# A change to a kernel

A Trainium2 kernel in Tile. Each change is traced through the code before it is run; then its result is given, and at the end why.

## The inputs

From the reference program:

~~~python
D_MODEL = 1024
BATCH = 1
SEQ = 1024
DEPTH = 1
D_MIX = D_MODEL
D_HYENA = D_MIX // 2
D_ATTN = D_MIX - D_HYENA
HEAD_DIM = 64
N_Q_HEADS = D_ATTN // HEAD_DIM
N_KV_HEADS = N_Q_HEADS // 4
GQA_GROUP = N_Q_HEADS // N_KV_HEADS
WINDOW = 128
BLOCK = 128
ROPE_THETA = 10000.0
HYENA_ORDER = 2
SHORT_CONV = 3
FILTER_EMB = 33
FILTER_HIDDEN = 64
N_DIRS = 2
DECAY_TARGET = 1e-2
FAST_DECAY_PCT = 0.3
SLOW_DECAY_PCT = 1.5
EPS = 1e-6
N_HY_PROJ = (HYENA_ORDER + 1) * D_HYENA
D_KV = N_KV_HEADS * HEAD_DIM
D_IN = N_HY_PROJ + D_HYENA + D_ATTN + 2 * D_KV + D_ATTN
kernel_name = "hymba_hyena_swa_hybrid_encoder"
F32 = jnp.float32
_drawn_inputs = setup_inputs
def setup_inputs(seed: int = 0) -> dict:
    key = jax.random.key(seed)
    ks = jax.random.split(key, 24)
    nrm = lambda k, shape, s: jax.random.normal(k, shape, F32) * s
    return {
        'x': nrm(ks[0], (BATCH, SEQ, D_MODEL), 1.0),
        'norm_g': 1.0 + nrm(ks[1], (DEPTH, D_MODEL), 0.02),
        'w_in': nrm(ks[2], (DEPTH, D_MODEL, D_IN), D_MODEL ** -0.5),
        'conv_w': nrm(ks[3], (DEPTH, SHORT_CONV, N_HY_PROJ), SHORT_CONV ** -0.5),
        'conv_b': nrm(ks[4], (DEPTH, N_HY_PROJ), 0.01),
        'filt_w1': nrm(ks[5], (DEPTH, FILTER_EMB, FILTER_HIDDEN), FILTER_EMB ** -0.5),
        'filt_b1': nrm(ks[6], (DEPTH, FILTER_HIDDEN), 0.1),
        'filt_w2': nrm(ks[7], (DEPTH, FILTER_HIDDEN, FILTER_HIDDEN), FILTER_HIDDEN ** -0.5),
        'filt_b2': nrm(ks[8], (DEPTH, FILTER_HIDDEN), 0.1),
        'filt_w3': nrm(ks[9], (DEPTH, FILTER_HIDDEN, FILTER_HIDDEN), FILTER_HIDDEN ** -0.5),
        'filt_b3': nrm(ks[10], (DEPTH, FILTER_HIDDEN), 0.1),
        'filt_w4': nrm(ks[11], (DEPTH, FILTER_HIDDEN, HYENA_ORDER * N_DIRS * D_HYENA), FILTER_HIDDEN ** -0.5),
        'filt_sin_freq': 1.0 + nrm(ks[12], (DEPTH, FILTER_HIDDEN), 0.02),
        'hyena_bias': nrm(ks[13], (DEPTH, HYENA_ORDER, D_HYENA), 1.0),
        'q_norm_g': 1.0 + nrm(ks[14], (DEPTH, HEAD_DIM), 0.02),
        'k_norm_g': 1.0 + nrm(ks[15], (DEPTH, HEAD_DIM), 0.02),
        'attn_sink': nrm(ks[16], (DEPTH, N_Q_HEADS), 0.5),
        'hy_out_norm_g': 1.0 + nrm(ks[17], (DEPTH, D_HYENA), 0.02),
        'attn_out_norm_g': 1.0 + nrm(ks[18], (DEPTH, D_ATTN), 0.02),
        'w_out': nrm(ks[19], (DEPTH, D_MIX, D_MODEL), D_MIX ** -0.5),
    }
def setup_inputs(seed=0):
    import zlib
    import numpy as np
    out = dict(_drawn_inputs(seed))
    spreads = {}
    factors = {'filt_sin_freq': 4.912,
     'q_norm_g': 8.0,
     'k_norm_g': 8.0,
     'attn_sink': 8.0,
     'hy_out_norm_g': 35.867,
     'attn_out_norm_g': 34.316,
     'conv_b': 4.243}
    for name, (base, spread) in spreads.items():
        noise = np.random.default_rng([zlib.crc32(name.encode()), seed]).standard_normal(out[name].shape)
        drawn = base * np.exp(spread * noise) if base else spread * noise
        out[name] = __import__('jax').numpy.asarray(drawn.astype(out[name].dtype))
    for name, factor in factors.items():
        out[name] = (out[name] * factor).astype(out[name].dtype)
    return out
~~~

## The kernel

This version passes the check below.

~~~python
import math
from contextlib import ExitStack
import numpy as np
import concourse.bass as bass
import concourse.tile as tile
from concourse import mybir
F32 = mybir.dt.float32
F32R = mybir.dt.float32r
BF16 = mybir.dt.bfloat16
I32 = mybir.dt.int32
AF = mybir.ActivationFunctionType
ALU = mybir.AluOpType
AX = mybir.AxisListType
PSUM = bass.MemoryType.PSUM
DRAM = bass.MemoryType.DRAM
P = 128
S = 1024
DM = 1024
R8 = 8
CH = 128
NEG = -1.0e30
EPS = 1e-6
NG, NF, NM, NT = 3, 3, 2, 1
PREP, LAG = 1, 10
XL, WR, SHARE0 = 2, 2, 6
SHARE = (1.1, 1.1, 1.1, 1.1)
RT = math.sqrt(0.5)
TWO_PI_A = 6.28125
TWO_PI_B = 2.0 * math.pi - 6.28125
MAGIC = 12582912.0
def view(ap, off, dims):
    return bass.AP(
        tensor=ap.tensor, offset=ap.offset + off, ap=[list(ap.ap[0])] + [list(d) for d in dims]
    )
class Kernel:
    def __init__(self, tc, a, out, dbg=None):
        self.tc, self.nc, self.a, self.out = tc, tc.nc, a, out
        self.dbg = dbg or {}
        self.n = 0
    def dump(self, name, ap):
        if name in self.dbg:
            self.nc.sync.dma_start(self.dbg[name], ap)
    def nm(self, s):
        self.n += 1
        return f"{s}_{self.n}"
    def rsqrt(self, pool, ssq, n, inv_n, steps=None):
        nc = self.nc
        v = pool.tile([P, n], F32, tag=f"rsv{n}", name=self.nm("rsv"))
        vh = pool.tile([P, n], F32, tag=f"rsh{n}", name=self.nm("rsh"))
        t = pool.tile([P, n], F32, tag=f"rst{n}", name=self.nm("rst"))
        y = pool.tile([P, n], F32, tag=f"rsy{n}", name=self.nm("rsy"))
        V = nc.vector
        ops = [
            lambda: V.tensor_scalar(out=v, in0=ssq, scalar1=inv_n, scalar2=EPS, op0=ALU.mult, op1=ALU.add),
            lambda: V.tensor_scalar(
                out=vh, in0=ssq, scalar1=-0.5 * inv_n, scalar2=-0.5 * EPS, op0=ALU.mult, op1=ALU.add
            ),
            lambda: V.tensor_scalar(
                out=y.bitcast(I32), in0=v.bitcast(I32), scalar1=-0.5, scalar2=float(0x5F3759DF),
                op0=ALU.mult, op1=ALU.add,
            ),
        ]
        if n == 1:
            newton = [lambda: V.tensor_scalar(out=t, in0=y, scalar1=y, scalar2=vh, op0=ALU.mult, op1=ALU.mult)]
        else:
            newton = [
                lambda: V.tensor_tensor(out=t, in0=y, in1=y, op=ALU.mult),
                lambda: V.tensor_tensor(out=t, in0=t, in1=vh, op=ALU.mult),
            ]
        newton.append(lambda: V.scalar_tensor_tensor(out=y, in0=t, scalar=1.5, in1=y, op0=ALU.add, op1=ALU.mult))
        ops += 3 * newton
        if steps is None:
            for f in ops:
                f()
        else:
            steps += ops
        return y
    def constants(self, cp):
        nc, a = self.nc, self.a
        self.ident = cp.tile([P, P], F32, name="ident")
        nc.sync.dma_start(self.ident, a["ident"])
        self.identr = cp.tile([P, P], F32R, name="identr")
        nc.scalar.copy(self.identr, self.ident)
        self.identb = cp.tile([P, P], BF16, name="identb")
        nc.scalar.copy(self.identb, self.ident)
        self.conv_w = cp.tile([P, 12, 3], F32, name="conv_w")
        nc.sync.dma_start(self.conv_w, a["conv_w"])
        self.conv_b = cp.tile([P, 12], F32, name="conv_b")
        nc.sync.dma_start(self.conv_b, a["conv_b"])
        self.gn = cp.tile([P, 8], F32, name="gn")
        nc.sync.dma_start(self.gn, a["out_g"])
        self.gx = cp.tile([P, 8], F32, name="gx")
        nc.scalar.dma_start(self.gx, a["norm_g"])
        self.ones = cp.tile([P, P], F32, name="ones")
        nc.vector.memset(self.ones, 1.0)
        self.zssq = cp.tile([P, 4, 8], F32, name="zssq")
    def load_x(self, xp):
        self.xt = []
        for h in range(2):
            xt = xp.tile([P, 8, 512], F32, tag="x", name=self.nm("x"), bufs=2)
            for k in range(0, 8, 2):
                self.nc.sync.dma_start(xt[:, k : k + 2], self.a["x_t"][h][:, k : k + 2])
            self.xt.append(xt)
    def prepare_x(self, h, xp, ps):
        nc = self.nc
        V = nc.vector
        xt = self.xt[h]
        acc = xp.tile([P, 512], F32, tag="xa", name=self.nm("xa"))
        for k in range(8):
            sq = xp.tile([P, 512], F32, tag="xsq", name=self.nm("xsq"), bufs=3)
            if k == 0:
                nc.scalar.activation(acc, xt[:, k], AF.Square)
            else:
                nc.scalar.activation(sq, xt[:, k], AF.Square)
                V.tensor_tensor(out=acc, in0=acc, in1=sq, op=ALU.add)
        pt = ps.tile([P, 4, 2], F32, tag="g", name=self.nm("xss"))
        for t in range(4):
            nc.tensor.matmul(
                pt[:, t, 0:1], acc[:, t * P : (t + 1) * P], self.ones[:, 0:1], start=True, stop=True
            )
        rstd = self.rsqrt(xp, pt[:, :, 0:1].rearrange("p a b -> p (a b)"), 4, 1.0 / DM)
        row = ps.tile([P, 512], F32, tag="g", name=self.nm("xr"))
        for t in range(4):
            dg = xp.tile([P, P], F32, tag="dg", name=self.nm("dg"), bufs=2)
            V.tensor_scalar(out=dg, in0=self.ident, scalar1=rstd[:, t : t + 1], scalar2=None, op0=ALU.mult)
            nc.tensor.matmul(row[:, t * P : (t + 1) * P], self.ones, dg, start=True, stop=True)
        sl = slice(512 * h, 512 * h + 512)
        for k in range(8):
            V.scalar_tensor_tensor(
                out=xt[:, k], in0=xt[:, k], scalar=self.gx[:, k : k + 1], in1=row, op0=ALU.mult, op1=ALU.mult
            )
            hi = self.h_hi[:, k, sl]
            nc.scalar.copy(hi, xt[:, k])
            e = nc.gpsimd if k % XL == XL - 1 else V
            e.tensor_tensor(out=self.h_lo[:, k, sl], in0=xt[:, k], in1=hi.bitcast(F32), op=ALU.subtract)
    def project(self, ct, evac):
        nc = self.nc
        raw = self.wp.tile([P, 8, P], F32, tag="wraw", name=self.nm("wraw"))
        nc.sync.dma_start(raw, self.a["w_in"][ct])
        hi = self.wp.tile([P, 8, P], F32R, tag="whi", name=self.nm("whi"))
        lo = self.wp.tile([P, 8, P], F32R, tag="wlo", name=self.nm("wlo"))
        nc.scalar.copy(hi, raw)
        self.wlo_engine.tensor_tensor(out=lo, in0=raw, in1=hi.bitcast(F32), op=ALU.subtract)
        for h in range(2):
            pt = self.pj.tile([P, 512], F32, tag="proj", name=self.nm("proj"))
            sl = slice(512 * h, 512 * h + 512)
            for k in range(8):
                nc.tensor.matmul(pt, hi[:, k], self.h_hi[:, k, sl], start=k == 0, stop=False)
                nc.tensor.matmul(pt, hi[:, k], self.h_lo[:, k, sl], start=False, stop=False)
                nc.tensor.matmul(pt, lo[:, k], self.h_hi[:, k, sl], start=False, stop=k == 7)
            evac(h, pt)
            yield 5.2
    def hyena_tile(self, n, s, sp, ps):
        nc = self.nc
        ct = 4 * n + s
        raw = sp.tile([P, S], F32, tag="raw", name=self.nm("hraw"))
        sc = sp.tile([P, S], F32, tag="sc", name=self.nm("hsc"))
        def evac(h, pt):
            nc.scalar.copy(raw[:, 512 * h : 512 * h + 512], pt)
        yield from self.project(ct, evac)
        w = self.conv_w
        nc.gpsimd.tensor_scalar(
            out=sc, in0=raw, scalar1=w[:, ct, 1:2], scalar2=self.conv_b[:, ct : ct + 1],
            op0=ALU.mult, op1=ALU.add,
        )
        for o, i, j in ((slice(1, S), slice(0, S - 1), 0), (slice(0, S - 1), slice(1, S), 2)):
            nc.vector.scalar_tensor_tensor(
                out=sc[:, o], in0=raw[:, i], scalar=w[:, ct, j : j + 1], in1=sc[:, o],
                op0=ALU.mult, op1=ALU.add,
            )
        taps = sc.rearrange("p (b a) -> p a b", a=8)
        u = raw.rearrange("p (a c) -> p a c", a=8)
        for h in range(2):
            pt = ps.tile([P, 4, P], F32, tag="g", name=self.nm("uT"))
            for k in range(4):
                t = 4 * h + k
                nc.tensor.transpose(pt[:, k, :], taps[:, t], self.ident)
            nc.scalar.copy(u[:, 4 * h : 4 * h + 4, :], pt)
        nc.sync.dma_start(self.hy[n, s], u)
    def gate_tile(self, c, sp):
        nc = self.nc
        raw = sp.tile([P, S], F32, tag="raw", name=self.nm("graw"))
        def evac(h, pt):
            nc.scalar.activation(raw[:, 512 * h : 512 * h + 512], pt, AF.Silu)
        yield from self.project((12 if c < 4 else 18) + c, evac)
        nc.scalar.mul(raw, raw, self.gn[:, c : c + 1])
        nc.sync.dma_start(self.gt[:, c], raw)
    def rope_table(self, qk, ap):
        nc, a = self.nc, self.a
        gq = ap.tile([P, 2, 64], F32, tag="gq", name=self.nm("gq"), bufs=2)
        nc.scalar.dma_start(gq, a["qk_g"][qk].partition_broadcast(P))
        tab = ap.tile([P, 2, 8, 64], F32, tag="tab", name=self.nm("tab"), bufs=2)
        nc.scalar.dma_start(tab, a["rope"])
        for cs in range(2):
            nc.vector.tensor_tensor(
                out=tab[:, cs], in0=tab[:, cs], in1=view(gq[:, cs], 0, [[0, 8], [1, 64]]), op=ALU.mult
            )
        return tab
    def pair_weights(self, p, ap):
        nc = self.nc
        hi = ap.tile([P, 2, 8, P], F32R, tag="phi", name=self.nm("phi"))
        lo = ap.tile([P, 2, 8, P], F32R, tag="plo", name=self.nm("plo"))
        for c in range(2):
            raw = self.wp.tile([P, 8, P], F32, tag="wraw", name=self.nm("praw"))
            nc.sync.dma_start(raw, self.a["w_in"][16 + 2 * p + c])
            nc.scalar.copy(hi[:, c], raw)
            self.wlo_engine.tensor_tensor(out=lo[:, c], in0=raw, in1=hi[:, c].bitcast(F32), op=ALU.subtract)
        return hi, lo
    def qkv_half(self, p, w, tab, half, sp, ap):
        nc = self.nc
        V = nc.vector
        hi, lo = w
        raw = sp.tile([P, S], F32, tag="raw", name=self.nm("qraw"))
        for n in range(2):
            pt = self.pj.tile([P, 2, 2, P], F32, tag="proj", name=self.nm("qkv"))
            for b in range(2):
                j = 4 * half + 2 * n + b
                tok = slice(j * P, (j + 1) * P)
                for k in range(8):
                    hh, hl = self.h_hi[:, k, tok], self.h_lo[:, k, tok]
                    nc.tensor.matmul(pt[:, b], hh, hi[:, :, k], start=k == 0, stop=False)
                    nc.tensor.matmul(pt[:, b], hh, lo[:, :, k], start=False, stop=False)
                    nc.tensor.matmul(pt[:, b], hl, hi[:, :, k], start=False, stop=k == 7)
            nc.scalar.copy(raw[:, 512 * n : 512 * n + 512], pt.rearrange("p a b c -> p (a b c)"))
            yield 5.2
        nh = 4 if p < 2 else 2
        x = raw.rearrange("p (j h d) -> p j h d", j=4, h=4)[:, :, 0:nh]
        m = sp.tile([P, S], F32, tag="sc", name=self.nm("qm"))
        m = view(m, 0, [[nh * 64, 4], [64, nh], [1, 64]])
        nc.scalar.activation(m, x, AF.Square)
        ssq = ap.tile([P, 4 * nh], F32, tag=f"qssq{nh}", name=self.nm("qssq"))
        V.tensor_reduce(out=ssq, in_=view(m, 0, [[64, 4 * nh], [1, 64]]), axis=AX.X, op=ALU.add)
        r = self.rsqrt(ap, ssq, 4 * nh, 1.0 / 64)
        if p < 2:
            V.tensor_scalar(out=r, in0=r, scalar1=0.125, scalar2=None, op0=ALU.mult)
        V.tensor_tensor(out=x, in0=x, in1=view(r[:], 0, [[nh, 4], [1, nh], [0, 64]]), op=ALU.mult)
        tab = tab[:, :, 4 * half : 4 * half + 4]
        for d in range(2):
            V.tensor_tensor(
                out=m[:, :, :, 32 * d : 32 * d + 32], in0=x[:, :, :, 32 - 32 * d : 64 - 32 * d],
                in1=view(tab[:, 1], 32 * d, [[64, 4], [0, nh], [1, 32]]), op=ALU.mult,
            )
        V.tensor_tensor(out=x, in0=x, in1=view(tab[:, 0], 0, [[64, 4], [0, nh], [1, 64]]), op=ALU.mult)
        V.tensor_tensor(out=x, in0=x, in1=m, op=ALU.add)
        dst = self.qd[4 * half : 4 * half + 4, :, 256 * p : 256 * p + 256].rearrange("j r c -> r j c")
        nc.sync.dma_start(dst, raw.rearrange("p (j c) -> p j c", j=4))
        yield 0.0
    def filter_mlp(self, mp, keep, ps):
        nc, a = self.nc, self.a
        zT = mp.tile([66, 512], F32, name="zT")
        nc.scalar.dma_start(zT, a["zT"])
        w1 = mp.tile([66, P], F32, name="w1")
        w23 = mp.tile([P, 2, P], F32, name="w23")
        nc.vector.memset(w1, 0.0)
        nc.vector.memset(w23, 0.0)
        fb = mp.tile([P, 4], F32, name="fb")
        for h in range(2):
            r = slice(64 * h, 64 * h + 64)
            nc.scalar.dma_start(w1[33 * h : 33 * h + 33, r], a["filt_w1"])
            nc.scalar.dma_start(w23[r, 0, r], a["filt_w2"])
            nc.scalar.dma_start(w23[r, 1, r], a["filt_w3"])
            nc.scalar.dma_start(fb[r, :], a["filt_b"])
        V = nc.vector
        h = None
        for l in range(3):
            pt = ps.tile([P, 512], F32, tag="g", name=self.nm("mlp"))
            if l == 0:
                nc.tensor.matmul(pt, w1, zT, start=True, stop=True)
            else:
                nc.tensor.matmul(pt, w23[:, l - 1, :], h, start=True, stop=True)
            y = mp.tile([P, 512], F32, tag="my", name=self.nm("my"))
            k = mp.tile([P, 512], F32, tag="mk", name=self.nm("mk"))
            V.tensor_scalar(
                out=y, in0=pt, scalar1=fb[:, l : l + 1], scalar2=fb[:, 3:4], op0=ALU.add, op1=ALU.mult
            )
            V.tensor_scalar(
                out=k, in0=y, scalar1=1.0 / (2.0 * math.pi), scalar2=MAGIC, op0=ALU.mult, op1=ALU.add
            )
            V.tensor_scalar(out=k, in0=k, scalar1=-MAGIC, scalar2=None, op0=ALU.add)
            V.scalar_tensor_tensor(out=y, in0=k, scalar=-TWO_PI_A, in1=y, op0=ALU.mult, op1=ALU.add)
            V.scalar_tensor_tensor(out=y, in0=k, scalar=-TWO_PI_B, in1=y, op0=ALU.mult, op1=ALU.add)
            V.tensor_scalar(
                out=y, in0=y, scalar1=3.1415925, scalar2=-3.1415925, op0=ALU.min, op1=ALU.max
            )
            h = mp.tile([P, 512], F32, tag="mh", name=self.nm("mh"), bufs=2)
            nc.scalar.activation(h, y, AF.Sin)
        hh = keep.tile([P, S], F32R, name="hh")
        hl = keep.tile([64, S], F32R, name="hl")
        self.hh, self.hl = hh, hl
        for n in range(2):
            cols, src = slice(512 * n, 512 * n + 512), h[64 * n : 64 * n + 64]
            for k in range(2):
                nc.scalar.copy(hh[64 * k : 64 * k + 64, cols], src)
            own = hh[64 * n : 64 * n + 64, cols]
            V.tensor_tensor(out=hl[:, cols], in0=src, in1=own.bitcast(F32), op=ALU.subtract)
        self.h3 = h
    def filter_weights(self, mp, keep, ps):
        nc, a = self.nc, self.a
        V = nc.vector
        h = self.h3
        w4 = mp.tile([64, 2, 2, 4, CH], F32, name="w4")
        nc.scalar.dma_start(w4, a["filt_w4"].rearrange("h (o d s c) -> h o d s c", o=2, d=2, s=4))
        wd = mp.tile([64, 2, 4, 2, CH], F32, name="wd")
        for o in range(2):
            for d, op in ((0, ALU.add), (1, ALU.subtract)):
                V.tensor_tensor(out=wd[:, o, :, d, :], in0=w4[:, o, 0], in1=w4[:, o, 1], op=op)
        self.wf = keep.tile([P, 2, 4, 2, CH], F32R, name="wf")
        nc.scalar.copy(self.wf[0:64], wd)
        V.tensor_tensor(out=self.wf[64:128], in0=wd, in1=self.wf[0:64].bitcast(F32), op=ALU.subtract)
        self.e0 = keep.tile([33, 512], F32, name="e0")
        hb = mp.tile([1, 2, 512], F32, name="hb")
        nc.scalar.dma_start(hb, a["hyena_bias"])
        for o in range(2):
            pt = ps.tile([1, 512], F32, tag="g", name=self.nm("e0p"))
            nc.tensor.matmul(pt, h[0:64, 0:1], w4[0:64, o, 0].rearrange("p s c -> p (s c)"), start=True, stop=True)
            V.tensor_tensor(out=self.e0[32 * o : 32 * o + 1], in0=pt, in1=hb[:, o], op=ALU.add)
    def filter_spectrum(self, o, s, fp, ps):
        nc = self.nc
        V = nc.vector
        ADD, SUB = ALU.add, ALU.subtract
        dec = fp.tile([P, 8, CH], F32, tag="dec", name=self.nm("dec"), bufs=1)
        nc.sync.dma_start(dec, self.a["decay"][s])
        eo = fp.tile([P, 8, 2, CH], F32, tag="eo", name=self.nm("eo"), bufs=1)
        wf = self.wf[:, o, s].rearrange("p e c -> p (e c)")
        for t in range(0, 8, 2):
            pt = ps.tile([P, 2, 2, CH], F32, tag="f", name=self.nm("gen"))
            for k in range(2):
                pf = pt[:, k].rearrange("p e c -> p (e c)")
                cols = slice((t + k) * P, (t + k + 1) * P)
                nc.tensor.matmul(pf, self.hh[:, cols], wf, start=True, stop=False)
                nc.tensor.matmul(pf, self.hl[:, cols], wf[0:64], start=False, stop=True)
            V.tensor_tensor(
                out=eo[:, t : t + 2], in0=pt, in1=view(dec[:, t], 0, [[CH, 2], [0, 2], [1, CH]]), op=ALU.mult
            )
            yield 1.1
        V.tensor_copy(eo[0:1, 0, 0, :], self.e0[32 * o : 32 * o + 1, s * CH : (s + 1) * CH])
        pos, neg = self.d, self.dn
        def dft(out, terms):
            for n, (m, t, e) in enumerate(terms):
                nc.tensor.matmul(out, m, eo[:, t, e], start=n == 0, stop=n == len(terms) - 1)
        def x_part(out, t):
            if t in (0, 4):
                dft(out[:, 0], [(pos[:, t, 0], t, 0)])
                dft(out[:, 1], [(pos[:, t, 1], t, 1)])
            else:
                dft(out[:, 0], [(pos[:, t, 0], t, 0), (pos[:, 8 - t, 0], 8 - t, 0)])
                dft(out[:, 1], [(pos[:, t, 1], t, 1), (pos[:, 8 - t, 1], 8 - t, 1)])
        def y_part(out, t):
            dft(out[:, 0], [(pos[:, t, 1], t, 0), (neg[:, 2 + t, :], 8 - t, 0)])
            dft(out[:, 1], [(neg[:, t - 1, :], t, 1), (pos[:, 8 - t, 0], 8 - t, 1)])
        def bank(a, b):
            pt = ps.tile([P, 2, 2, CH], F32, tag="f", name=self.nm("dft"))
            for k, (f, t) in enumerate((a, b)):
                f(pt[:, k], t)
            return pt
        def tmp(tag, n=2):
            return fp.tile([P, n, 2, CH], F32, tag=tag, name=self.nm(tag), bufs=1)
        def copied(pt):
            t = fp.tile([P, 2, 2, CH], F32, tag="c0", name=self.nm("fc"), bufs=2)
            nc.scalar.copy(t, pt)
            return t
        def tt(out, x, y, op):
            V.tensor_tensor(out=out, in0=x, in1=y, op=op)
        kt = fp.tile([P, 8, 2, CH], F32, tag="kt", name=self.nm("kt"), bufs=1)
        def two(q, r):
            return view(kt[:], q * 2 * CH, [[(r - q) * 2 * CH, 2], [1, 2 * CH]])
        flat = [[1, 2 * CH]]
        tq = tmp("t")
        x04 = copied(bank((x_part, 0), (x_part, 4)))
        tt(tq[:, 0], x04[:, 0], x04[:, 1], ADD)
        tt(tq[:, 1], x04[:, 0], x04[:, 1], SUB)
        xy2 = bank((x_part, 2), (y_part, 2))
        gh = fp.tile([P, 2, 2, 2, CH], F32, tag="b4", name=self.nm("gh"))
        tt(gh[:, 0], tq, xy2, ADD)
        tt(gh[:, 1], tq, xy2, SUB)
        yield 2.4
        xy1 = copied(bank((x_part, 1), (y_part, 1)))
        xy3 = bank((x_part, 3), (y_part, 3))
        uv = fp.tile([P, 2, 2, 2, CH], F32, tag="b4", name=self.nm("uv"))
        tt(uv[:, 0], xy1, xy3, ADD)
        tt(uv[:, 1], xy1, xy3, SUB)
        yield 1.4
        W = 2 * CH
        g01 = view(gh[:], 0, [[2 * W, 2]] + flat)
        h01 = view(gh[:], W, [[2 * W, 2]] + flat)
        uv0 = view(uv[:], 0, [[3 * W, 2]] + flat)
        tt(two(0, 2), g01, uv0, ADD)
        tt(two(4, 6), g01, uv0, SUB)
        uw = tmp("t")
        tt(uw[:, 0], uv[:, 1, 0], uv[:, 0, 1], ADD)
        tt(uw[:, 1], uv[:, 1, 0], uv[:, 0, 1], SUB)
        uwf = view(uw[:], 0, [[W, 2]] + flat)
        for q, r, c in ((1, 7, RT), (5, 3, -RT)):
            V.scalar_tensor_tensor(out=two(q, r), in0=uwf, scalar=c, in1=h01, op0=ALU.mult, op1=ADD)
        yield 3.2
        return kt
    def butterfly(self, s, d, out, inverse, bp):
        V = self.nc.vector
        ADD, SUB = ALU.add, ALU.subtract
        ef = bp.tile([P, 2, 2, 2, CH], F32, tag="b4", name=self.nm("ef"))
        ml = bp.tile([P, 2, 2, 2, CH], F32, tag="b4", name=self.nm("ml"))
        V.tensor_tensor(out=ef[:, 0], in0=s[:, 0:2], in1=s[:, 2:4], op=ADD)
        V.tensor_tensor(out=ef[:, 1], in0=s[:, 0:2], in1=s[:, 2:4], op=SUB)
        V.tensor_tensor(out=ml[:, 0], in0=d[:, 0:2], in1=d[:, 2:4, ::-1], op=ADD)
        V.tensor_tensor(out=ml[:, 1], in0=d[:, 0:2], in1=d[:, 2:4, ::-1], op=SUB)
        def dst(q0, c0, q1, c1):
            if inverse:
                q0, q1 = (8 - q0) % 8, (8 - q1) % 8
            o0, o1 = (2 * q0 + c0) * CH, (2 * q1 + c1) * CH
            return view(out[:], o0, [[o1 - o0, 2], [1, CH]])
        e0, f0, e1, f1 = ef[:, 0, 0], ef[:, 0, 1], ef[:, 1, 0], ef[:, 1, 1]
        ap_, mp_, am, mm = ml[:, 0, 0], ml[:, 0, 1], ml[:, 1, 0], ml[:, 1, 1]
        V.tensor_tensor(out=dst(0, 0, 0, 1), in0=e0, in1=f0, op=ADD)
        V.tensor_tensor(out=dst(4, 0, 4, 1), in0=e0, in1=f0, op=SUB)
        V.tensor_tensor(out=dst(2, 0, 6, 1), in0=e1, in1=f1[:, ::-1], op=ADD)
        V.tensor_tensor(out=dst(6, 0, 2, 1), in0=e1, in1=f1[:, ::-1], op=SUB)
        gp = bp.tile([P, 2, CH], F32, tag="gp", name=self.nm("gp"), bufs=1)
        gm = bp.tile([P, 2, CH], F32, tag="gm", name=self.nm("gm"), bufs=1)
        V.tensor_tensor(out=gp, in0=mp_, in1=mm[:, ::-1], op=ADD)
        V.tensor_tensor(out=gm, in0=mm, in1=mp_[:, ::-1], op=SUB)
        for o, c, x, y in (
            (dst(1, 0, 7, 1), RT, gp, ap_),
            (dst(5, 0, 3, 1), -RT, gp, ap_),
            (dst(7, 0, 1, 1), RT, gm, am),
            (dst(3, 0, 5, 1), -RT, gm, am),
        ):
            V.scalar_tensor_tensor(out=o, in0=x, scalar=c, in1=y, op0=ALU.mult, op1=ADD)
    def long_conv(self, kt, u, gate, out, bp, ps):
        nc = self.nc
        V = nc.vector
        ADD, SUB, MUL = ALU.add, ALU.subtract, ALU.mult
        def dft(t):
            pt = ps.tile([P, 2, 2, CH], F32, tag="f", name=self.nm("fw"))
            for k in range(2):
                for c in range(2):
                    nc.tensor.matmul(pt[:, k, c], self.d[:, t + k, c], u[:, t + k], start=True, stop=True)
            return pt
        sm = bp.tile([P, 4, 2, CH], F32, tag="b4", name=self.nm("sm"))
        df = bp.tile([P, 4, 2, CH], F32, tag="b4", name=self.nm("df"))
        for t in (0, 2):
            p0 = dft(t)
            c0 = bp.tile([P, 2, 2, CH], F32, tag="c0", name=self.nm("c0"), bufs=2)
            nc.scalar.copy(c0, p0)
            p4 = dft(t + 4)
            V.tensor_tensor(out=sm[:, t : t + 2], in0=c0, in1=p4, op=ADD)
            V.tensor_tensor(out=df[:, t : t + 2], in0=c0, in1=p4, op=SUB)
            yield 1.3
        x = bp.tile([P, 8, 2, CH], F32, tag="x", name=self.nm("X"))
        self.butterfly(sm, df, x, False, bp)
        yield 5.5
        y = bp.tile([P, 8, 2, CH], F32, tag="eo", name=self.nm("Y"), bufs=1)
        def spread(c):
            return view(kt[:], c * CH, [[2 * CH, 8], [0, 2], [1, CH]])
        V.tensor_tensor(out=y, in0=x, in1=spread(1), op=MUL)
        V.tensor_tensor(out=x, in0=x, in1=spread(0), op=MUL)
        yield 4.4
        V.tensor_tensor(out=x[:, :, 0], in0=x[:, :, 0], in1=y[:, :, 1], op=SUB)
        V.tensor_tensor(out=x[:, :, 1], in0=x[:, :, 1], in1=y[:, :, 0], op=ADD)
        sm = bp.tile([P, 4, 2, CH], F32, tag="b4", name=self.nm("ism"))
        df = bp.tile([P, 4, 2, CH], F32, tag="b4", name=self.nm("idf"))
        V.tensor_tensor(out=sm, in0=x[:, 0:4], in1=x[:, 4:8], op=ADD)
        V.tensor_tensor(out=df, in0=x[:, 0:4], in1=x[:, 4:8], op=SUB)
        yield 4.4
        v = bp.tile([P, 8, 2, CH], F32, tag="x", name=self.nm("V"))
        self.butterfly(sm, df, v, True, bp)
        yield 5.5
        for t in (0, 4):
            pt = ps.tile([P, 4, CH], F32, tag="f", name=self.nm("inv"))
            for k in range(4):
                for c in range(2):
                    nc.tensor.matmul(pt[:, k], self.di[:, t + k, c], v[:, t + k, c], start=c == 0, stop=c == 1)
            V.tensor_tensor(out=out[:, t : t + 4], in0=pt, in1=gate[:, t : t + 4], op=MUL)
            yield 0.6
    def hyena_quarter(self, s, bp, ps):
        nc = self.nc
        kt = self.kt
        def rows(tag, bufs):
            return bp.tile([P, 8, CH], F32, tag=tag, name=self.nm(tag), bufs=bufs)
        u, g1, g2 = rows("u", 2), rows("g", 2), rows("g", 2)
        for n, t in enumerate((u, g1, g2)):
            nc.sync.dma_start(t, self.hy[n, s])
        z = rows("u", 2)
        yield from self.long_conv(kt, u, g1, z, bp, ps)
        kt = yield from self.filter_spectrum(1, s, bp, ps)
        z2 = rows("u", 2)
        yield from self.long_conv(kt, z, g2, z2, bp, ps)
        for t in range(8):
            sq = bp.tile([P, 2, CH], F32, tag="gp", name=self.nm("zsq"), bufs=1)[:, 0]
            nc.scalar.activation(sq, z2[:, t], AF.Square, accum_out=self.zssq[:, s, t : t + 1])
        nc.sync.dma_start(self.zd[s], z2)
        if s < 3:
            self.kt = yield from self.filter_spectrum(0, s + 1, bp, ps)
    def attention_setup(self, ap):
        nc, a = self.nc, self.a
        V = nc.vector
        self.mask3 = ap.tile([P, 3, P], F32, name="mask3", bufs=1)
        nc.scalar.dma_start(self.mask3, a["mask_max"])
        mt = ap.tile([P, 3, P], F32, tag="mj", name="mt", bufs=1)
        nc.scalar.dma_start(mt[:, 0:2], a["mask_t"])
        self.mtb = ap.tile([P, 2, P], BF16, name="mtb", bufs=1)
        nc.scalar.copy(self.mtb, mt[:, 0:2])
        self.sink = ap.tile([P, 8], F32, name="sink", bufs=1)
        nc.scalar.dma_start(self.sink, a["attn_sink"].partition_broadcast(P))
        one = ap.tile([P, 2], F32, name="one", bufs=1)
        V.memset(one[:, 0:1], 1.0)
        V.memset(one[:, 1:2], 0.0)
        self.one = one
        self.kt1 = ap.tile([P, 2, S], F32R, name="kt1", bufs=1)
        self.kt2 = ap.tile([66, 2, S], F32R, name="kt2", bufs=1)
        self.vv = ap.tile([P, 8, 2, 66], F32, name="vv", bufs=1)
        nc.scalar.copy(self.vv[:, :, :, 64:66], view(one[:], 0, [[0, 16], [1, 2]]).rearrange("p (a b) c -> p a b c", a=8))
    def block_operands(self, j, ap, ps):
        nc = self.nc
        V = nc.vector
        raw = ap.tile([P, 12, 64], F32, tag="qkv", name=self.nm("qkv"))
        nc.sync.dma_start(raw.rearrange("p h d -> p (h d)"), self.qd[j])
        qq = ap.tile([P, 8, 130], F32R, tag="qq", name=self.nm("qq"), bufs=2)
        nc.scalar.copy(qq[:, :, 64:128], raw[:, 0:8])
        V.tensor_tensor(out=qq[:, :, 0:64], in0=raw[:, 0:8], in1=qq[:, :, 64:128].bitcast(F32), op=ALU.subtract)
        nc.scalar.copy(qq[:, :, 129:130], self.mask3[:, 1, 0:8].rearrange("p (a b) -> p a b", b=1))
        kk = ap.tile([P, 2, 194], F32R, tag="kk", name=self.nm("kk"), bufs=1)
        nc.scalar.copy(
            view(kk[:], 0, [[194, 2], [64, 2], [1, 64]]), view(raw[:, 8:10], 0, [[64, 2], [0, 2], [1, 64]])
        )
        V.tensor_tensor(out=kk[:, :, 128:192], in0=raw[:, 8:10], in1=kk[:, :, 0:64].bitcast(F32), op=ALU.subtract)
        nc.scalar.copy(kk[:, :, 192:194], view(self.one[:], 0, [[0, 2], [1, 2]]))
        nc.scalar.copy(self.vv[:, j, :, 0:64], raw[:, 10:12])
        for lo, n_, dst in ((0, P, self.kt1), (P, 66, self.kt2)):
            pt = ps.tile([P, 2, P], F32R, tag="m", name=self.nm("kT"))
            for g in range(2):
                nc.tensor.transpose(pt[0:n_, g], kk[:, g, lo : lo + n_], self.identr)
            nc.scalar.copy(dst[0:n_, :, j * P : (j + 1) * P], pt[0:n_].bitcast(F32))
        return qq
    def attention_max(self, j, qq, ap, ps):
        nc = self.nc
        V = nc.vector
        k0, k1 = max(j - 1, 0), min(j + 1, 7)
        nk = k1 - k0 + 1
        mask = self.mask3[:, 1 - (j - k0) : 1 - (j - k0) + nk]
        mx = ap.tile([P, 8], F32, tag="mx", name=self.nm("mx"))
        qa, qb = [], []
        for g in range(2):
            pt = ps.tile([P, 4, P], F32R, tag="m", name=self.nm("aT"))
            for h in range(4):
                nc.tensor.transpose(pt[:, h], qq[:, 4 * g + h, 0:128], self.identr)
            at = ap.tile([P, 4, P], F32R, tag="qa", name=self.nm("qa"), bufs=4)
            nc.scalar.copy(at, pt.bitcast(F32))
            qa.append(at)
        for g in range(2):
            for h in range(4):
                pm = ps.tile([P, 3, P], F32, tag="m", name=self.nm("smax"))
                nc.tensor.matmul(
                    pm[:, 0:nk].rearrange("p a b -> p (a b)"), qa[g][:, h],
                    self.kt1[:, g, k0 * P : (k1 + 1) * P], start=True, stop=True,
                )
                junk = ap.tile([P, 3, P], F32, tag="mj", name=self.nm("mj"), bufs=1)
                V.tensor_tensor_reduce(
                    out=junk[:, 0:nk], in0=pm[:, 0:nk], in1=mask, op0=ALU.add, op1=ALU.max,
                    scale=1.0, scalar=NEG, accum_out=mx[:, 4 * g + h : 4 * g + h + 1],
                )
        V.tensor_tensor(out=mx, in0=mx, in1=self.sink, op=ALU.max)
        negm = qq[:, :, 128:129].rearrange("p a b -> p (a b)")
        V.tensor_scalar(out=negm, in0=mx, scalar1=-1.0, scalar2=None, op0=ALU.mult)
        es = ap.tile([P, 8], F32, tag="es", name=self.nm("es"))
        V.tensor_tensor(out=es, in0=self.sink, in1=negm.bitcast(F32), op=ALU.add)
        nc.scalar.activation(es, es, AF.Exp)
        for g in range(2):
            pt = ps.tile([P, 4, P], F32R, tag="m", name=self.nm("bT"))
            for h in range(4):
                nc.tensor.transpose(pt[0:66, h], qq[:, 4 * g + h, 64:130], self.identr)
            bt = ap.tile([66, 4, P], F32R, tag="qb", name=self.nm("qb"), bufs=4)
            nc.scalar.copy(bt, pt[0:66].bitcast(F32))
            qb.append(bt)
        o = ap.tile([P, 8, 64], F32, tag="ao", name=self.nm("ao"), bufs=3)
        return j, k0, nk, qa, qb, es, o
    def attention_scores(self, blk, g, hp, ap, ps):
        nc = self.nc
        j, k0, nk, qa, qb, es, o = blk
        st = ps.tile([P, 4, 2 * P], F32, tag="st", name=self.nm("st"))
        av = qa[g][:, 2 * hp : 2 * hp + 2].rearrange("p a b -> p (a b)")
        bv = qb[g][:, 2 * hp : 2 * hp + 2].rearrange("p a b -> p (a b)")
        for n in range(nk):
            kb = k0 + n
            edge = 0 if kb < j else (1 if kb > j else None)
            keys = slice(kb * P, (kb + 1) * P)
            nc.tensor.matmul(st[:, n], self.kt1[:, g, keys], av, start=True, stop=False)
            nc.tensor.matmul(st[:, n], self.kt2[:, g, keys], bv, start=False, stop=edge is None)
            if edge is not None:
                nc.tensor.matmul(
                    st[:, n].rearrange("p (a b) -> p a b", a=2), self.identb,
                    view(self.mtb[:, edge], 0, [[0, 2], [1, P]]), start=False, stop=True,
                )
        pf = ap.tile([P, 3, 2 * P], F32, tag="pf", name=self.nm("pf"), bufs=3)
        nc.scalar.activation(pf[:, 0:nk], st[:, 0:nk], AF.Exp)
        return pf
    def attention_values(self, blk, g, hp, probs, ap, ps):
        nc = self.nc
        V = nc.vector
        j, k0, nk, qa, qb, es, o = blk
        pv = ps.tile([P, 2, 66], F32, tag="pv", name=self.nm("pv"))
        for h in range(2):
            for n in range(nk):
                cols = slice(h * P, (h + 1) * P)
                nc.tensor.matmul(pv[:, h], probs[:, n, cols], self.vv[:, k0 + n, g], start=n == 0, stop=n == nk - 1)
        h0 = 4 * g + 2 * hp
        den = ap.tile([P, 2], F32, tag="den", name=self.nm("den"))
        V.tensor_tensor(out=den, in0=pv[:, :, 64:65].rearrange("p a b -> p (a b)"), in1=es[:, h0 : h0 + 2], op=ALU.add)
        V.reciprocal(den, den)
        V.tensor_tensor(
            out=o[:, h0 : h0 + 2], in0=pv[:, :, 0:64], in1=view(den[:], 0, [[1, 2], [0, 64]]), op=ALU.mult
        )
    def attention_norm(self, blk, ap):
        nc = self.nc
        of = blk[-1].rearrange("p h d -> p (h d)")
        sq = ap.tile([P, 512], F32, tag="mj", name=self.nm("osq"), bufs=1)
        ssq = ap.tile([P, 1], F32, tag="ossq", name=self.nm("ossq"))
        nc.scalar.activation(sq, of, AF.Square, accum_out=ssq)
        rstd = self.rsqrt(ap, ssq, 1, 1.0 / 512)
        nc.scalar.mul(of, of, rstd[:, 0:1])
        nc.sync.dma_start(self.od[blk[0]], of)
    def output_weights(self, c, op, sp):
        nc = self.nc
        raw = sp.tile([P, DM], F32, tag="wraw", name=self.nm("woraw"))
        nc.sync.dma_start(raw, self.a["w_out"][c * P : (c + 1) * P])
        nc.scalar.copy(self.woh[:, c], raw)
        nc.gpsimd.tensor_tensor(out=self.wol[:, c], in0=raw, in1=self.woh[:, c].bitcast(F32), op=ALU.subtract)
    def hyena_output(self, c, rstd, sp, ps):
        nc = self.nc
        V = nc.vector
        g = sp.tile([P, S], F32, tag="gate", name=self.nm("gate"))
        nc.sync.dma_start(g, self.gt[:, c])
        y = sp.tile([P, 8, P], F32, tag="y", name=self.nm("y"))
        nc.sync.dma_start(y, self.zd[c])
        for t in range(8):
            nc.scalar.mul(y[:, t], y[:, t], rstd[:, t : t + 1])
        for h in range(2):
            pt = ps.tile([P, 4, P], F32, tag="t", name=self.nm("yT"))
            for k in range(4):
                nc.tensor.transpose(pt[:, k], y[:, 4 * h + k], self.ident)
            gv = g.rearrange("p (b a) -> p a b", a=8)[:, 4 * h : 4 * h + 4]
            V.tensor_tensor(out=gv, in0=pt, in1=gv, op=ALU.mult)
        nc.scalar.copy(self.yh[:, c], g)
        V.tensor_tensor(out=self.yl[:, c], in0=g, in1=self.yh[:, c].bitcast(F32), op=ALU.subtract)
    def output_operands(self, j, op, ps):
        nc, a = self.nc, self.a
        V = nc.vector
        rows = slice(j * P, (j + 1) * P)
        xt = op.tile([P, DM], F32, tag="xr", name=self.nm("xr"))
        nc.sync.dma_start(xt, a["x"][rows])
        g = op.tile([P, 4, P], F32, tag="ga", name=self.nm("ga"))
        nc.sync.dma_start(g, self.gt[:, 4:8, rows])
        of = op.tile([P, 512], F32, tag="of", name=self.nm("of"))
        nc.sync.dma_start(of, self.od[j])
        pt = ps.tile([P, 4, P], F32, tag="t", name=self.nm("oT"))
        for c in range(4):
            nc.tensor.transpose(pt[:, c], of[:, c * P : (c + 1) * P], self.ident)
        V.tensor_tensor(out=g, in0=pt, in1=g, op=ALU.mult)
        ah = op.tile([P, 4, P], F32R, tag="ah", name=self.nm("ah"))
        al = op.tile([P, 4, P], F32R, tag="al", name=self.nm("al"))
        nc.scalar.copy(ah, g)
        V.tensor_tensor(out=al, in0=g, in1=ah.bitcast(F32), op=ALU.subtract)
        return j, xt, ah, al
    def output_part(self, blk, n, c0, po):
        nc = self.nc
        j, xt, ah, al = blk
        rows = slice(j * P, (j + 1) * P)
        cols = slice(512 * n, 512 * n + 512)
        for c in range(c0, c0 + 4):
            yh, yl = (self.yh[:, c, rows], self.yl[:, c, rows]) if c < 4 else (ah[:, c - 4], al[:, c - 4])
            nc.tensor.matmul(po, yh, self.woh[:, c, cols], start=c == 0, stop=False)
            nc.tensor.matmul(po, yh, self.wol[:, c, cols], start=False, stop=False)
            nc.tensor.matmul(po, yl, self.woh[:, c, cols], start=False, stop=c == 7)
        if c0 == 4:
            nc.vector.tensor_tensor(out=xt[:, cols], in0=po, in1=xt[:, cols], op=ALU.add)
            nc.sync.dma_start(self.out[rows, cols], xt[:, cols])
    def run(self):
        tc, nc, a = self.tc, self.nc, self.a
        with ExitStack() as top:
            def pool(stack, name, bufs, **kw):
                return stack.enter_context(tc.tile_pool(name=name, bufs=bufs, reuse_waits="tile", **kw))
            def banks(stack, name, side="left", **tags):
                p = tc.tile_pool(name=name, bufs=1, space=PSUM, reuse_waits="tile", side=side)
                return Banks(stack.enter_context(p), tags)
            dp = top.enter_context(tc.tile_pool(name="scratch", bufs=1, space=DRAM))
            self.gt = dp.tile([P, 8, S], F32, name="gt")
            self.qd = dp.tile([8, P, 768], F32, name="qd")
            self.zd = [dp.tile([P, 8, CH], F32, name=f"zd{s}") for s in range(4)]
            self.hy = {
                (n, s): dp.tile([P, 8, CH], F32, name=f"hy{n}{s}") for n in range(3) for s in range(4)
            }
            self.od = [dp.tile([P, 512], F32, name=f"od{j}") for j in range(8)]
            cp = pool(top, "const", 1)
            self.constants(cp)
            left, right, psum = ExitStack(), ExitStack(), ExitStack()
            hp = pool(left, "hT", 1)
            self.h_hi = hp.tile([P, 8, S], F32R, name="h_hi")
            self.h_lo = hp.tile([P, 8, S], F32R, name="h_lo")
            sp = Defaults(pool(left, "stage", 1), raw=2, sc=1)
            self.wp = Defaults(pool(left, "w", 2), whi=2, wlo=2, wraw=WR)
            self.wlo_engine = nc.gpsimd
            self.pj = pool(psum, "pj", 2, space=PSUM)
            psr = ExitStack()
            pg = banks(psum, "psG", g=NG)
            pf = banks(psr, "psF", side="right", f=NF)
            ps = Both(pg, pf)
            keep = pool(right, "mlpk", 1, side="right")
            qs = ExitStack()
            qp = pool(qs, "qkv", 1)
            def run_all(*gens):
                for g in gens:
                    for _ in g:
                        pass
            def chain(*gens):
                for g in gens:
                    yield from g
            def weave(a, b, share, whole=True):
                ta = tb = 0.0
                while a is not None or b is not None:
                    if a is None and not whole:
                        return
                    if b is None or (a is not None and ta * share <= tb):
                        try:
                            ta += next(a)
                        except StopIteration:
                            a = None
                    else:
                        try:
                            tb += next(b)
                        except StopIteration:
                            b = None
            H = [[self.hyena_tile(n, s, sp, ps) for n in range(3)] for s in range(4)]
            G = [self.gate_tile(c, sp) for c in range(8)]
            with ExitStack() as px:
                mp = pool(px, "mlp", 1, side="right")
                with ExitStack() as py:
                    xp = pool(py, "x", 1, side="right")
                    self.load_x(xp)
                    self.prepare_x(0, xp, ps)
                    w = self.pair_weights(2, qp)
                    tab_k = self.rope_table(1, qp)
                    self.prepare_x(1, xp, ps)
                    self.filter_mlp(mp, keep, ps)
                self.filter_weights(pool(px, "w4", 1, side="right"), keep, ps)
            tab_q = self.rope_table(0, qp)
            dpool = pool(right, "dft", 1, side="right")
            self.d = dpool.tile([P, 8, 2, P], F32, name="d")
            self.dn = dpool.tile([P, 6, P], F32, name="dn")
            self.di = dpool.tile([P, 8, 2, P], F32, name="di")
            nc.scalar.dma_start(self.d, a["dft"])
            nc.scalar.dma_start(self.dn, a["dft_neg"])
            nc.scalar.dma_start(self.di, a["dft_inv"])
            cpool = Defaults(pool(right, "spectrum", 1, side="right"), b4=4)
            def first():
                yield from chain(*(self.qkv_half(2, w, tab_k, h, sp, qp) for h in range(2)))
                yield from H[0][0]
                for p in range(2):
                    v = self.pair_weights(p, qp)
                    yield from chain(*(self.qkv_half(p, v, tab_q, h, sp, qp) for h in range(2)))
                    yield from H[0][1 + p]
            def spectrum():
                self.kt = yield from self.filter_spectrum(0, 0, cpool, ps)
            weave(spectrum(), first(), SHARE0)
            qs.close()
            bp = Split(cpool, Defaults(pool(right, "conv", 1, side="right"), x=1), ("x", "u", "g", "gp", "gm"))
            fill = [H[1] + G[0:3], H[2] + G[3:6], H[3] + G[6:8]]
            for s in range(3):
                weave(self.hyena_quarter(s, bp, ps), chain(*fill[s]), SHARE[s])
            left.close()
            psum.close()
            ap = pool(top, "attn", 2)
            pa = banks(top, "psA", st=1, m=NM, pv=1)
            def attention():
                self.attention_setup(ap)
                qq = {j: self.block_operands(j, ap, pa) for j in range(2)}
                yield 1.0
                blk = {0: self.attention_max(0, qq.pop(0), ap, pa)}
                yield 1.0
                units = [(j, g, hp) for j in range(8) for g in range(2) for hp in range(2)]
                probs = {0: self.attention_scores(blk[0], 0, 0, ap, pa)}
                for n, (j, g, hp) in enumerate(units):
                    k = n % 4
                    if k == 0 and j < 6:
                        qq[j + 2] = self.block_operands(j + 2, ap, pa)
                    if n + 1 < len(units):
                        nj, ng, nhp = units[n + 1]
                        probs[n + 1] = self.attention_scores(blk[nj], ng, nhp, ap, pa)
                    if k == 1 and j < 7:
                        blk[j + 1] = self.attention_max(j + 1, qq.pop(j + 1), ap, pa)
                    self.attention_values(blk[j], g, hp, probs.pop(n), ap, pa)
                    if k == 1 and j > 0:
                        self.attention_norm(blk.pop(j - 1), ap)
                    yield 3.0
                self.attention_norm(blk.pop(7), ap)
                yield 0.0
            att = attention()
            weave(self.hyena_quarter(3, bp, ps), att, SHARE[3], whole=False)
            right.close()
            psr.close()
            ps = banks(top, "psB", side="right", o=2, t=NT)
            op = pool(top, "out", 1, side="right")
            self.woh = op.tile([P, 8, DM], F32R, name="woh")
            self.wol = op.tile([P, 8, DM], F32R, name="wol")
            self.yh = op.tile([P, 4, S], F32R, name="yh")
            self.yl = op.tile([P, 4, S], F32R, name="yl")
            bp = pool(top, "blockO", 2, side="right")
            xp = pool(top, "hy_out", 1, side="right")
            def preparation():
                ztot = xp.tile([P, 8], F32, name="ztot")
                nc.vector.tensor_reduce(
                    out=ztot, in_=self.zssq.rearrange("p s t -> p t s"), axis=AX.X, op=ALU.add
                )
                rstd = self.rsqrt(xp, ztot, 8, 1.0 / 512)
                for c in range(8):
                    self.output_weights(c, op, xp)
                    if c < 4:
                        self.hyena_output(c, rstd, xp, ps)
                    yield
            def output_block(j):
                ready = self.output_operands(j, bp, ps)
                yield
                po = [ps.tile([P, 512], F32, tag="o", name=self.nm("po")) for _ in range(2)]
                for k in range(4):
                    self.output_part(ready, k % 2, 4 * (k // 2), po[k % 2])
                    yield
            def outputs():
                nxt = output_block(0)
                next(nxt)
                for j in range(8):
                    cur = nxt
                    for k in range(4):
                        if k == 3 and j < 7:
                            nxt = output_block(j + 1)
                            next(nxt)
                        next(cur)
                        yield
            prep, outs = preparation(), outputs()
            n = 0
            for _ in att:
                for _ in range(PREP):
                    next(prep, None)
                if n >= LAG:
                    next(outs)
                n += 1
            for _ in outs:
                pass
class Defaults:
    def __init__(self, pool, **tags):
        self.pool, self.tags = pool, tags
    def tile(self, shape, dtype, tag, name, bufs=None):
        return self.pool.tile(shape, dtype, tag=tag, name=name, bufs=self.tags.get(tag, bufs or 1))
class Split:
    def __init__(self, first, second, tags):
        self.pools, self.tags = (first, second), tags
    def tile(self, shape, dtype, tag, name, bufs=None):
        return self.pools[tag in self.tags].tile(shape, dtype, tag=tag, name=name, bufs=bufs)
class Both:
    def __init__(self, *pools):
        self.of = {t: p for p in pools for t in p.tags}
    def tile(self, shape, dtype, tag, name):
        return self.of[tag].tile(shape, dtype, tag, name)
class Banks:
    def __init__(self, pool, tags):
        self.pool, self.tags = pool, tags
    def tile(self, shape, dtype, tag, name, bufs=None):
        return self.pool.tile(shape, dtype, tag=tag, name=name, bufs=self.tags[tag])
def shape_constants():
    f32 = np.float32
    i = np.arange(P)
    c = {"ident": np.eye(P, dtype=f32)}
    ang = 2.0 * np.pi * np.outer(8 * i[:, None] + np.arange(8), i + 0.5).reshape(P, 8, P) / 2048.0
    d = np.stack([np.cos(ang), -np.sin(ang)], axis=2)
    c["dft"] = d.astype(f32)
    c["dft_neg"] = np.concatenate([-d[:, 1:4, 0], -d[:, 5:8, 1][:, ::-1]], axis=1).astype(f32)
    c["dft_inv"] = (d / 1024.0).transpose(3, 1, 2, 0).astype(f32)
    tok = (8 * i[None, :] + np.arange(8)[:, None]).reshape(-1)
    t = np.linspace(0.0, 1.0, S, dtype=f32)
    f = np.linspace(1e-4, 15, 16, dtype=f32)
    w = (2.0 * math.pi * np.arange(S, dtype=f32) / S).astype(f32)
    fw = (f[None, :] * w[:, None]).astype(f32)
    z = np.concatenate([t[:, None], np.cos(fw), -np.sin(fw)], axis=1).astype(f32)[tok]
    c["zT"] = np.concatenate([z[:512].T, z[512:].T], axis=0)
    deltas = np.linspace(math.log(1e-2) / 1.5, math.log(1e-2) / 0.3, 512, dtype=f32)
    decay = np.exp(-t[:, None] * np.abs(deltas)[None, :]).astype(f32)
    c["decay"] = decay.reshape(P, 8, 4, CH).transpose(2, 0, 1, 3)
    pos = (128 * np.arange(8)[None, :] + i[:, None]).astype(f32)
    inv = (10000.0 ** (-np.arange(32, dtype=f32) / 32)).astype(f32)
    an = (pos[:, :, None] * inv).astype(f32)
    co, si = np.cos(an), np.sin(an)
    c["rope"] = np.stack([np.concatenate([co, co], -1), np.concatenate([-si, si], -1)], axis=1).astype(f32)
    left = np.where(i[:, None] <= i[None, :], 0.0, NEG).astype(f32)
    right = np.where(i[None, :] <= i[:, None], 0.0, NEG).astype(f32)
    c["mask_max"] = np.stack([left, np.zeros_like(left), right], axis=1)
    c["mask_t"] = np.stack([left.T, right.T], axis=1)
    return c
def laid_out(x):
    f = {}
    f["x"] = x["x"][0]
    f["x_t"] = x["x"][0].reshape(2, 512, 8, P).transpose(0, 3, 2, 1)
    f["norm_g"] = x["norm_g"][0].reshape(8, P).T
    f["w_in"] = x["w_in"][0].reshape(8, P, 26, P).transpose(2, 1, 0, 3)
    f["conv_w"] = x["conv_w"][0].reshape(3, 12, P).transpose(2, 1, 0)
    f["conv_b"] = x["conv_b"][0].reshape(12, P).T
    f["out_g"] = np.concatenate([x["hy_out_norm_g"][0], x["attn_out_norm_g"][0]]).reshape(8, P).T
    f["filt_w1"] = x["filt_w1"][0]
    f["filt_w2"] = x["filt_w2"][0]
    f["filt_w3"] = x["filt_w3"][0]
    f["filt_w4"] = x["filt_w4"][0]
    f["filt_b"] = np.stack([x["filt_b1"][0], x["filt_b2"][0], x["filt_b3"][0], x["filt_sin_freq"][0]], axis=1)
    f["hyena_bias"] = x["hyena_bias"]
    q, k = x["q_norm_g"][0], x["k_norm_g"][0]
    f["qk_g"] = np.stack([np.stack([g, np.concatenate([g[32:], g[:32]])]) for g in (q, k)])
    f["attn_sink"] = x["attn_sink"][0]
    f["w_out"] = x["w_out"][0]
    f.update(shape_constants())
    return {n: np.ascontiguousarray(v) for n, v in f.items()}
def kernel(**inputs):
    import concourse.bacc as bacc
    from concourse.bass_utils import run_bass_kernel_spmd
    arrays = laid_out({n: np.asarray(v) for n, v in inputs.items()})
    nc = bacc.Bacc("TRN2", target_bir_lowering=False, num_devices=1)
    aps, given = {}, {}
    for n, v in arrays.items():
        aps[n] = nc.dram_tensor(f"in_{n}", v.shape, mybir.dt.from_np(v.dtype), kind="ExternalInput").ap()
        given[f"in_{n}"] = v
    out = nc.dram_tensor("out_x", (S, DM), F32, kind="ExternalOutput").ap()
    with tile.TileContext(nc) as tc:
        Kernel(tc, aps, out).run()
    r = run_bass_kernel_spmd(nc, [given], core_ids=[0])
    return r.results[0]["out_x"].reshape(1, S, DM)
~~~

## The check

Each version is built for the chip and then run in the instruction-level simulator with its race detector on. The run must end, and the outputs must be finite and agree with the reference within bounds. A version can fail by a data race, a semaphore race, a deadlock, NaN or inf, wrong values, a read of memory that it has not written, or a refusal by the build. The simulator fills memory that was never written with NaN and refuses most reads of bytes that still belong to an earlier tile. Tile gives a tile its slot at its first write; tiles of one tag take their slots in the order in which the code first writes them, while other ready work may be reordered; a deadlock over slots is found when the kernel is built.

## Change 1, to the kernel above

~~~diff
--- before.py
+++ after.py
@@ -21,9 +21,9 @@
 NEG = -1.0e30
 EPS = 1e-6
 NG, NF, NM, NT = 3, 3, 2, 1
-PREP, LAG = 1, 10
+PREP, LAG = 1, 6
 XL, WR, SHARE0 = 2, 2, 6
-SHARE = (1.1, 1.1, 1.1, 1.1)
+SHARE = (1.1, 1.1, 1.1, 0.6)
 RT = math.sqrt(0.5)
 TWO_PI_A = 6.28125
 TWO_PI_B = 2.0 * math.pi - 6.28125
~~~

### Trace

1. The diff has two hunk lines.
 - `PREP, LAG = 1, 6`: LAG drops from 10 to 6. It gates `next(outs)` in the last loop of `run`, so it moves the reads of `woh`, `wol`, `yh`, `yl`, `od[j]`, `gt`, and the tags `xr`, `ga`, `of`, `ah`, `al`, `o`, `t`.
 - `SHARE[3]` goes from 1.1 to 0.6. It is used only in `weave(self.hyena_quarter(3, bp, ps), att, SHARE[3], whole=False)` and sets how many attention items run before `right.close()`. No shape, tag or buffer count changes.

2. How many attention items does the weave consume? `attention()` yields 1.0, 1.0, then 32 units of 3.0, then 0.0: 35 items, numbered 0 to 34. One `long_conv` yields 2·1.3 + 5.5 + 4.4 + 4.4 + 5.5 + 2·0.6 = 23.6. `filter_spectrum` yields 4·1.1 + 2.4 + 1.4 + 3.2 = 11.4. Quarter 3 skips the last spectrum (`if s < 3`), so its total is 58.6.
 The rule `ta * share <= tb` starts with ta 1.3 (0.78), item 0 brings tb to 1; ta 2.6 (1.56), tb 2; ta 8.1 (4.86), tb 5. At the end ta 57.4 (34.44), tb 35; ta 58.0 (34.8) and 58.6 (35.16), tb 38. Next `a` raises StopIteration and `whole=False` returns. tb 38 is 1 + 1 + 12·3, so 14 items ran; the last loop starts at item 14. Under 1.1 the end was tb 65, 23 items.

3. Is hyena quarter 3 complete when `right.close()` and `psr.close()` run? `a` becomes None only on its StopIteration, so `zd[3]` and `zssq[:, 3]` are traced before that. Attention is cut at a yield, where its state lives in `ap` and `psA`, both on `top` and not closed. Closed.

4. Does the last loop still run `preparation` far enough? It has 35 − 14 = 21 trips, n = 0..20. After trip n the weights for c = 0..n are written, and c < 4 also writes `yh` and `yl`. Order per trip: attention item, `next(prep, None)`, then outs.
 n = 6, first outs step: c = 0..6 are done. `output_operands(0)` runs, then `output_part(ready, 0, 0, po[0])` with c 0..3. All written.
 n = 7: prep writes c = 7 first; outs does column half 1, c 0..3.
 n = 8: outs does c0 = 4, so c 4..7; `woh[:, 7]` came at n = 7. One step of margin, and the trace order of Tile carries the dependency. A LAG one step below 5 would have broken this; 6 does not.

5. Is `od[j]` written before `output_operands(j)` reads it? `attention_norm(blk.pop(j - 1), ap)` runs at unit 4j+1, so `od[j]` is written at item 4j + 7 for j ≤ 6, and `od[7]` at item 34. Outs step m runs at item 14 + 6 + m = 20 + m. Operands of block 0 come at step 0, item 20, against item 7. Block j ≥ 1 is prefetched at step 4j − 1, item 19 + 4j, against 4j + 7: item 23 against 11, 27 against 15, 31 against 19. Inside the loop outs steps 0..14 run, so blocks 0..3 are prefetched. Blocks 4..7 load in the tail `for _ in outs`, after item 34. Margin is 12 items; closed. The tail has 32 − 15 = 17 steps, so `next(outs)` never raises in the loop.

6. Can the new interleaving hold a slot across another first write? Tag `o` has 2 banks: both `po` of block j are finished at k = 3 before block j+1 first writes them. Tag `t` has 1 bank, and `yT` and `oT` are each drained by the multiply right after the transposes. `blockO` has 2 slots: operands of j+1 are first written while j is open and j−1 is finished. Attention tags are in other pools with unchanged internal order. Code order alone satisfies every slot, so no cycle is found.

7. PSUM: `psA` takes st 2 banks (4·256·4 = 4 KiB), m 2, pv 1, that is 5; `psB` takes o 2, t 1, that is 3; total 8. `po[0]` and `po[1]` stay open with attention matmuls between their parts, but in separate banks. The Trainium skill's PSUM page has a starting matmul clear only its own 2 KiB bank, so the partial sums survive. SBUF pools alive together are as before.

8. The values computed are the same; only order moves. The riskiest access is `self.woh[:, 7]` at n = 8, closed by `next(prep, None)` at n = 7 standing before `next(outs)`. The forecast is a pass.

Verdict before the run: it passes the check (chance of passing: 95 in 100).

### Result

The version passed the check.

## Why change 1 passed

A near version produced NaN or inf:

~~~text
NonfiniteError: od0_75 has 65536 nan elements, 100%
~~~

From that version to this one:

~~~diff
--- before.py
+++ after.py
@@ -22,7 +22,7 @@
 EPS = 1e-6
 NG, NF, NM, NT = 3, 3, 2, 1
-PREP, LAG = 1, 0
+PREP, LAG = 1, 6
 XL, WR, SHARE0 = 2, 2, 6
-SHARE = (1.1, 1.1, 1.1, 0.15)
+SHARE = (1.1, 1.1, 1.1, 0.6)
 RT = math.sqrt(0.5)
 TWO_PI_A = 6.28125
~~~

The rule, from the code's own order and the message: Tile tracks dependencies as the code issues them, so a read written ahead of its producer gets unwritten bytes. Nothing makes `output_operands` wait for `attention_norm`; only the counts place `od[j]` first.

`od[0]` is written at unit 5, attention item 7. In the near version a 0.15 share of the quarter's 58.6 ends the weave at tb 11, after 5 items. With `LAG` 0, the first trip runs item 5 and then `next(outs)`, which issues `nc.sync.dma_start(of, self.od[j])` for block 0 two items early. The simulator's NaN fill gives 65536 = 128·512 NaN elements, which is all of `od0_75`.

Here 0.6 consumes 14 items and `if n >= LAG:` holds outputs until item 20. Later `od[j]` come at item 4j + 7 against reads at 19 + 4j while attention runs.

The tightest place is `self.woh[:, 7]` and `self.wol[:, 7]`: `preparation` writes them at trip 7 and outputs first use them at trip 8. At `PREP` 1, `LAG` and not the share sets that spacing. With 0.6 and `LAG` 0, `od[0]` would be safe, but trip 0 would use columns 1 to 3 unwritten (not run).

On a chip. No chip run of this version is shown, and a pass in the simulator leaves that open.

The trace in hindsight. The forecast was right. Step 5 decided it: `od[0]` at item 7 against item 20, and a margin of 12 for later blocks; step 4 closed the weights. The recount agrees: 14 items, 21 trips, 15 loop steps, 17 tail steps, 23 items under 1.1. The pass settles the doubt over unwritten weights and `od` blocks, and over a slot cycle. Step 8 ranks the weights riskiest, with one trip of margin; the near run instead reports the `od` read, which step 5 had closed. No step rested on left-out lines.

To carry over. When a change to interleave shares or a lag moves a consumer generator against its producers, count the items consumed before the loop and compare, for each buffer, the trip of its first read with the trip of its write; check the DRAM scratch and the operand buffers separately.
